# A change to a kernel

A Trainium2 kernel in raw Bass for eight cores. Each change is traced through the code before it is run; then its result is given, and at the end why.

## The inputs

From the reference program:

~~~python
D_MODEL = 1024
BATCH = 1
SEQ = 1024
DEPTH = 1
D_MIX = D_MODEL
ATTN_HEADS = 8
HEAD_DIM = 64
D_ATTN = ATTN_HEADS * HEAD_DIM
D_CONV = D_MIX - D_ATTN
CONV_GROUPS = 8
CONV_K = 31
DILATED_PATTERNS = ((128, 1), (512, 4), (2048, 16))
BLK = 128
D_FF = 2816
D_IN = 3 * D_ATTN + 2 * D_CONV
EPS = 1e-6
kernel_name = "hybrid_dilated_attn_conformer_conv_macaron"
_drawn_inputs = setup_inputs
def setup_inputs(seed: int = 0) -> dict:
    key = jax.random.key(seed)
    ks = jax.random.split(key, 20)
    L = DEPTH
    def nrm(k, shape, scale):
        return jax.random.normal(k, shape, jnp.float32) * scale
    def gain(k, shape):
        return 1.0 + 0.02 * jax.random.normal(k, shape, jnp.float32)
    return {
        "x": jax.random.normal(ks[0], (BATCH, SEQ, D_MODEL), jnp.float32),
        "ffn1_norm": gain(ks[1], (L, D_MODEL)),
        "ffn1_w_gate": nrm(ks[2], (L, D_MODEL, D_FF), D_MODEL ** -0.5),
        "ffn1_w_up": nrm(ks[3], (L, D_MODEL, D_FF), D_MODEL ** -0.5),
        "ffn1_w_down": nrm(ks[4], (L, D_FF, D_MODEL), D_FF ** -0.5),
        "mix_norm": gain(ks[5], (L, D_MODEL)),
        "w_in": nrm(ks[6], (L, D_MODEL, D_IN), D_MODEL ** -0.5),
        "q_norm": gain(ks[7], (L, HEAD_DIM)),
        "k_norm": gain(ks[8], (L, HEAD_DIM)),
        "conv_w": nrm(ks[9], (L, CONV_K, D_CONV), CONV_K ** -0.5),
        "conv_b": nrm(ks[10], (L, D_CONV), 0.02),
        "conv_ln_g": gain(ks[11], (L, D_CONV)),
        "conv_ln_b": nrm(ks[12], (L, D_CONV), 0.02),
        "w_out": nrm(ks[13], (L, D_MIX, D_MODEL), D_MIX ** -0.5),
        "ffn2_norm": gain(ks[14], (L, D_MODEL)),
        "ffn2_w_gate": nrm(ks[15], (L, D_MODEL, D_FF), D_MODEL ** -0.5),
        "ffn2_w_up": nrm(ks[16], (L, D_MODEL, D_FF), D_MODEL ** -0.5),
        "ffn2_w_down": nrm(ks[17], (L, D_FF, D_MODEL), D_FF ** -0.5),
    }
def setup_inputs(seed=0):
    import zlib
    import numpy as np
    out = dict(_drawn_inputs(seed))
    spreads = {}
    factors = {'ffn1_norm': 6.081,
     'mix_norm': 5.854,
     'q_norm': 8.0,
     'k_norm': 8.0,
     'conv_b': 29.312,
     'conv_ln_g': 47.432,
     'conv_ln_b': 56.912,
     'ffn2_norm': 7.826}
    for name, (base, spread) in spreads.items():
        noise = np.random.default_rng([zlib.crc32(name.encode()), seed]).standard_normal(out[name].shape)
        drawn = base * np.exp(spread * noise) if base else spread * noise
        out[name] = __import__('jax').numpy.asarray(drawn.astype(out[name].dtype))
    for name, factor in factors.items():
        out[name] = (out[name] * factor).astype(out[name].dtype)
    return out
~~~

## The kernel

This version passes the check below. Parts that the changes do not touch are left out, as marked.

~~~python
import concourse.bass as bass
from concourse import mybir
from contextlib import ExitStack
F32 = mybir.dt.float32
F32R = mybir.dt.float32r
ALU = mybir.AluOpType
ACT = mybir.ActivationFunctionType
AX = mybir.AxisListType
SBUF = 16512
P = 128
CORES = 8
D = 1024
SEQ = 1024
DT = D // P
FF = 2816
FT = FF // P
CHUNKS = FT // 2
HEADS, DH = 8, 64
PAIRS = HEADS // 2
ATT = HEADS * DH
# ... lines 21 to 23 left out
NQ = P
# ... lines 25 to 30 left out
Q0 = P - TAIL
C0 = Q0 - (TAPS - 1)
CONV = HALF - C0
QS = slice(Q0, Q0 + WINDOW, STRIDE)
KOFF = [0, 128, 256, 384, 512, KEYS - P]
KT = len(KOFF)
KW = KT * P
V_ORDER = [0, 1, 2, 3, 5, 4]
BOFF = [0, 128, HALF - P]
UNIT = 1024
FRONT, BACK = slice(0, UNIT // 2), slice(UNIT // 2, UNIT)
U_FFN1 = 0
U_CONV = U_FFN1 + 6 * CHUNKS
U_Q = U_CONV + 2 * PAIRS
U_K = U_Q + 4
U_V = U_K + PAIRS
U_WO = U_V + 4
U_FFN2 = U_WO + DT
UNITS = U_FFN2 + 6 * CHUNKS
# ... lines 50 to 59 stand in the diff
KH_FREED, XH_FREED = 2, 5
PLAIN = 2
PRODUCTS = ("P1", "P6", "P2", "P5", "P7", "P3", "P4")
READS = ("V", "G0", "V2", "W", "U1", "G1", "U0")
LAST_READ = {"P6": "V", "P2": "G0", "P5": "V2", "P7": "U1", "P3": "G1", "P4": "U0"}
BLOCK = UNIT // 2
BLOCKS = 18
UNIT_SLOT = (0, 2, 6, 8)
X_B11, X_B21, X_B22, X_T1, X_T2, X_T3, X_T4 = range(7)
def gate_unit(k):
    return 6 * (k // 2) + 2 * (k % 2)
def pair_slot(k):
    return 2 * (k % 2)
def a22_slot(k):
    return 4 + k % 2
def sum_slot(k, i):
    return 6 + (4 * (k - PLAIN) + 4 + ("S2", "S1", "S3", "S4").index(i)) % 6
def half_slot(j):
    return 12 + 2 * (j % 3)
# ... lines 79 to 84 left out
def down_order():
    order = []
    for c in range(CHUNKS):
        if c in (0, CHUNKS - 1):
# ... lines 89 to 93 left out
def block_hi_order():
    order = [("front", 0), ("front", 1), ("back", 0), ("back", 1), ("unit", 2), ("unit", 3), ("half", 0), ("half", 1), ("key", X_T2),
             ("key", X_T1), ("pair", PLAIN), ("s12", PLAIN), ("key", X_T3), ("s34", PLAIN), ("key", X_T4), ("a22", PLAIN)]
    for k in range(PLAIN, FT):
        new = k + 1 < FT
        order += [("pair", k + 1), ("a22", k + 1)] if new else []
        order += [("half", k - 1)] if k > PLAIN else []
        order += [("s12", k + 1), ("s34", k + 1)] if new else [("half", k)]
# ... lines 102 to 114 left out
RAW_BASE = [16 * CHUNKS] * 2 + [16 + 32 * (CHUNKS - 1)] * 2 + [32 * len(range(i, FT, 3)) for i in range(3)] + [0] * 5
def half_done(j):
    c, h = divmod(j, 2)
    return 16 * (c + 1) if c in (0, CHUNKS - 1) else 16 * c + 8 * h + 8
# ... lines 119 to 132 left out
               + [SPLIT + KH_FREED + s for s in range(XH_FREED)] + [SPLIT + 1] + [SPLIT_ORDER[(U_WO - U_CONV + i) % SPLIT] for i in range(6, 8)])
RING = [(U_FFN2 - U_CONV - IN_PLACE + i) % RAW for i in range(RAW)]
RAW_FIRST = [R_TMP] + RING + [R_H, R_H + 1]
RAW_CYCLE = [R_TMP, RING[0], RING[1], R_H + 2, RING[2], RING[3], R_H + 3, R_H, R_H + 4, R_H + 1]
def slot_tables():
    raw, split = [], []
    for n in range(UNITS):
        m = n - U_FFN2
        if n < U_CONV:
            raw.append(None)
            split.append(None)
        elif m < 0:
            raw.append(R_PLACE + n - U_CONV if n < U_CONV + IN_PLACE else (n - U_CONV - IN_PLACE) % RAW)
            split.append(SPLIT_ORDER[(n - U_CONV) % SPLIT])
        else:
            first = len(RAW_FIRST)
            raw.append(RAW_FIRST[m] if m < first else RAW_CYCLE[(m - first) % len(RAW_CYCLE)])
            split.append(FREED_ORDER[m % SPLIT_SLOTS])
    return raw, split
# ... lines 152 to 161 stand in the diff
    return U_CONV + 4 <= n < U_WO + 4
C_G = {"ffn1": 0, "proj": 8, "ffn2": 16}
C_CW = 24
C_CB = C_CW + 4 * TAPS
C_LG = C_CB + 4
C_LB = C_LG + 4
C_QG = C_LB + 4
C_KG = C_QG + 1
C_N = C_KG + 1
S_NORM, S_ROWS, S_Q, S_K, S_N3, S_MAX, S_SUM, S_INV = 0, 6, 16, 24, 72, 80, 88, 96
S_N = 104
def build(nc, xT, stream, smalls, cols_in, ident_in, table_in, out):
    ctx = ExitStack()
    with ctx:
        def at(offset, name, shape, dt=F32):
            return nc.alloc_sbuf_tensor_at(name, shape, dt, offset=SBUF + offset)
        def sem(name):
            return ctx.enter_context(nc.semaphore(name))
# ... lines 180 to 194 left out
        consts = at(210176, "consts", [P, C_N])
# ... lines 196 to 212 left out
        mh = at(134144, "mh", [P, DT, NQ], F32R)
        wl = at(138240, "wl", [P, SPLIT, UNIT], F32R)
        ml = at(171008, "ml", [P, DT, NQ], F32R)
        ql = at(175104, "ql", [P, PAIRS, NQ], F32R)
        y = at(177152, "y", [P, 4, NQ])
        ps = ctx.enter_context(nc.psum_tensor("ps", [P, 8, 512], F32))
# ... lines 219 to 225 left out
        def x_plain(d, t, hi):
            if t and d < 4:
                return flat(kh if hi else kl, 2, 4 * HALF).rearrange("p (a n) -> p a n", n=HALF)[:, d, :]
            return (xoh if hi else xol)[:, X_B22 if t else (X_B11, X_B21)[d // 4], d % 4, :]
# ... lines 230 to 243 left out
        def split_buf(n, hi):
            s = SPLIT_OF[n]
            if s < SPLIT:
                return (wh if hi else wl)[:, s, :]
            s -= SPLIT
            if s < KH_FREED:
                return flat(kh if hi else kl, 0, UNIT, s * UNIT)
            return flat(xh if hi else xl, 0, UNIT, (s - KH_FREED) * UNIT)
        def value_out(i, hi):
            buf = xh if hi else xl
# ... lines 254 to 256 left out
        def value(p, i, hi):
            buf = xh if hi else xl
            return buf[:, 4, p * P:(p + 1) * P] if i == KT - 1 else buf[:, p, i * P:(i + 1) * P]
        def pair_probs(p, hi):
            if p % 2 == 0:
                return flat(xh if hi else xl, 4, 2 * KW, ATT)
            return flat(kh if hi else kl, 0, 2 * KW, PAIRS * KEYS - 2 * KW)
        def turned_probs(n, hi):
            return pair_probs(n // 2, hi).rearrange("p (b e k) -> p b e k", e=2, k=P)[:, :, n % 2, :]
        def turned_out(n):
            return flat(ps, 2 * (n % 2), KW).rearrange("p (b k) -> p b k", k=P)
        def probs(n):
            return h[:, 4 + n, :] if n < 4 else h[:, n - 4, :]
        def score_bank(n):
            return 2 if n % 2 == 0 else 0
        def gated_hi(k, t):
            return kh[:, k % 4, th(t)]
        def gated_lo(k, t):
            return kl[:, k % 4, th(t)]
        STAT_BANK = {"ffn1": 4, "proj": 6}
        SCALE_BANK = {"ffn1": (5, 6), "proj": (7, 6)}
        TAP_BANK = 7
        def gain_in(d):
            return ps[:, (2, 6)[d // 4] + d % 2, (d % 4 // 2) * P:(d % 4 // 2 + 1) * P]
        V_BANKS = (7, 0, 7, 6, 7, 6)
        x_in = [[sem(f"x_in{t}_{d}") for d in range(4)] for t in range(2)]
        g_in = sem("g_in")
        c_in = sem("c_in")
        table_there = sem("table_there")
        front_in = [sem(f"front_in{n}") for n in range(2)]
        block_hi = sem("block_hi")
        block_lo = sem("block_lo")
        sums = sem("sums")
        t_raw = sem("t_raw")
        t1_diff = sem("t1_diff")
        products = sem("products")
        p1_read = sem("p1_read")
        product_read = sem("product_read")
        gate_done = sem("gate_done")
        act_hi = sem("act_hi")
        act_lo = sem("act_lo")
        raw_in = [sem(f"raw_in{r}") for r in range(RAW_SLOTS)]
        w_hi = sem("w_hi")
        w_lo = {"dve": sem("w_lo_dve"), "pool": sem("w_lo_pool")}
        const_ready = sem("const_ready")
        norms = {ph: {k: sem(f"{ph}_{k}") for k in
                      ("sq", "acc", "stat", "root", "inv", "kept", "spread", "scale", "along", "hi", "lo0", "lo1")}
# ... lines 304 to 321 left out
        qs = {k: sem(f"q_{k}") for k in ("done", "sq", "sum", "root", "inv", "tok", "turn", "gain", "hi", "lo")}
        ks = {k: sem(f"k_{k}") for k in ("done", "raw", "sq", "stat", "root", "inv", "spread", "turn", "norm", "hi", "lo")}
        ln = {k: sem(f"ln_{k}") for k in ("mean", "cent", "sq", "var", "root", "inv", "scaled", "out", "hi", "lo")}
# ... lines 325 to 335 left out
        pt_lo = sem("pt_lo")
# ... lines 337 to 341 left out
        n3 = {k: sem(f"n3_{k}") for k in ("res", "sq", "sum", "root", "inv", "turn", "hi", "lo")}
        f2 = {k: sem(f"f2_{k}") for k in ("gu", "silu", "mul", "turn", "hi", "lo", "down")}
# ... lines 344 to 352 left out
        def wait_used(eng, n):
# ... lines 354 to 361 left out
            elif n < U_FFN2:
                if n < U_FFN2 - 1:
# ... lines 364 to 366 left out
            else:
                for c in range(CHUNKS):
# ... lines 369 to 392 left out
        def _(sp):
            def load_unit(n):
# ... lines 395 to 400 left out
                elif n >= U_FFN2:
# ... lines 402 to 429 left out
            sp.dma_start(consts[:, :], smalls).then_inc(g_in, 16)
# ... lines 431 to 464 left out
        def _(pool):
            def lo_part(n):
                pool.wait_ge(w_hi, n - U_CONV + 1)
                pool.tensor_tensor(split_buf(n, False), raw_buf(n), split_buf(n, True).bitcast(F32),
                                   ALU.subtract).then_inc(w_lo["pool"], 1)
# ... lines 470 to 480 left out
            lo_part(U_CONV + 4)
            lo_part(U_CONV + 5)
            lo_part(U_CONV + 6)
            lo_part(U_CONV + 7)
            for p in range(PAIRS):
# ... lines 486 to 488 left out
                lo_part(U_Q + 2 * p)
                lo_part(U_Q + 2 * p + 1)
            for n in range(U_V, U_FFN2):
                if lo_by_pool(n):
                    lo_part(n)
# ... lines 494 to 498 left out
        def _(act):
            def hi_part(n):
                wait_raw(act, n)
                before = last_before(SPLIT_OF, n)
                if before is not None:
                    wait_used(act, before)
                elif SPLIT_OF[n] > SPLIT:
                    act.wait_ge(o_done, PAIRS)
                elif n >= U_FFN2:
                    act.wait_ge(s_done, HEADS)
                elif n < U_CONV + IN_PLACE:
                    wait_product(act, FT - 2, ("P2", "P3")[n - U_CONV])
                elif n < U_CONV + 6:
                    wait_product(act, FT - 1, "P4")
                else:
                    act.wait_ge(down_done, half_done(FT - 3) if n == U_CONV + 6 else 16 * CHUNKS)
                nc.scalar.activation(split_buf(n, True), raw_buf(n), ACT.Copy).then_inc(w_hi, 1)
            def norm_hi(ph, t, d):
# ... lines 517 to 519 left out
                else:
                    act.wait_ge(down_added, 16 * (CHUNKS - 1) + 8 * t + d + 1)
                g = C_G[ph] + d
                out_hi = x_plain(d, t, True) if ph == "ffn1" else xh[:, d, th(t)]
                nc.scalar.activation(out_hi, h[:, d, th(t)], ACT.Copy, scale=consts[:, g:g + 1]).then_inc(m["hi"], 1)
# ... lines 525 to 535 left out
            def norm_spread(ph, t):
                m = norms[ph]
                act.wait_ge(m["kept" if ph == "ffn1" else "inv"], t + 1)
                nc.scalar.activation((spread1 if ph == "ffn1" else spread)[:, t * 384:t * 384 + 384].rearrange("p (b c) -> p b c", c=P),
                                     sm[:, 3 * t:3 * t + 3].unsqueeze(2).to_broadcast([P, 3, P]), ACT.Copy).then_inc(m["spread"], 1)
            def norm_along(ph, t):
                m = norms[ph]
                act.wait_ge(m["scale"], t + 1)
                if ph == "proj":
                    act.wait_ge(g_scaled[t], 2 * FT - PLAIN)
                nc.scalar.activation(along[:, t, :], ps[:, SCALE_BANK[ph][t], 0:HALF], ACT.Copy).then_inc(m["along"], 1)
            act.wait_ge(const_ready, 1)
            nc.scalar.activation(eps_col[:, 1:2], eps_col[:, 0:1], ACT.Sqrt)
            for n in range(2):
                act.wait_ge(front_in[n], 16)
                nc.scalar.activation(bh[:, UNIT_SLOT[n], :], br[:, UNIT_SLOT[n], :], ACT.Copy).then_inc(block_hi, 1)
            act.wait_ge(g_in, 16)
            for d in range(DT):
                if d == 4:
                    for n in range(2):
                        act.wait_ge(raw_in[(LANE_GATE, LANE_UP)[n]], 16)
                        nc.scalar.activation(bh[:, UNIT_SLOT[n] + 1, :], br[:, UNIT_SLOT[n] + 1, :], ACT.Copy).then_inc(block_hi, 1)
# ... lines 558 to 561 left out
            for n in (2, 3):
                act.wait_ge(raw_in[(LANE_GATE, LANE_UP)[n % 2] + 1], 16)
                nc.scalar.activation(two(bh, UNIT_SLOT[n]), two(br, UNIT_SLOT[n]), ACT.Copy).then_inc(block_hi, 1)
# ... lines 565 to 567 left out
            def gate_hi_plain(k, t):
                act.wait_ge(u_read[t], k + 1)
                nc.scalar.activation(gated_hi(k, t), tmp[:, 2 + t, :], ACT.Copy).then_inc(act_hi, 1)
            def pair_hi(k):
                wait_gate_in(act, k)
                nc.scalar.activation(two(bh, pair_slot(k)), two(br, pair_slot(k)), ACT.Copy).then_inc(block_hi, 1)
            def a22_hi(k):
                wait_up_in(act, k)
                nc.scalar.activation(bh[:, a22_slot(k), :], br[:, a22_slot(k), :], ACT.Copy).then_inc(block_hi, 1)
            def sums_hi(k, group):
                first = {"s12": "S2", "s34": "S3"}[group]
                act.wait_ge(sums, 4 * (k - PLAIN) + {"s12": 2, "s34": 4}[group])
                nc.scalar.activation(two(bh, sum_slot(k, first)), two(br, sum_slot(k, first)), ACT.Copy).then_inc(block_hi, 1)
            def half_hi(j):
                act.wait_ge(raw_in[LANE_HALF + j % 3], 32 * (j // 3 + 1))
                nc.scalar.activation(two(bh, half_slot(j)), two(br, half_slot(j)), ACT.Copy).then_inc(block_hi, 1)
            def turned_hi_x(i, done):
# ... lines 585 to 589 left out
                nc.scalar.activation(xoh[:, i, :, :].rearrange("p a n -> p (a n)"), xraw[:, i, :, :].rearrange("p a n -> p (a n)"),
                                     ACT.Copy).then_inc(block_hi, 1)
# ... lines 592 to 621 left out
            for k in range(PLAIN, FT):
# ... lines 623 to 628 left out
                nc.scalar.activation(tmp[:, 0, :], ps[:, product_bank(k, "P1"), 0:HALF], ACT.Copy).then_inc(p1_read, 1)
# ... lines 630 to 642 left out
                else:
                    hi_part(U_CONV)
                    hi_part(U_CONV + 1)
# ... lines 646 to 650 left out
                nc.scalar.activation(kh[:, k % 4, :], flat(tmp, 2, KEYS), ACT.Copy).then_inc(act_hi, 1)
            hi_part(U_CONV + 2)
            hi_part(U_CONV + 3)
# ... lines 654 to 656 left out
            hi_part(U_CONV + 4)
            hi_part(U_CONV + 5)
# ... lines 659 to 662 left out
            hi_part(U_CONV + 6)
# ... lines 664 to 667 left out
            hi_part(U_CONV + 7)
            norm_along("proj", 0)
            for p in range(PAIRS):
# ... lines 671 to 675 left out
                hi_part(U_Q + 2 * p)
                hi_part(U_Q + 2 * p + 1)
                if p == 1:
# ... lines 679 to 681 left out
                    nc.scalar.activation(hq[:, :], flat(ps, 4, D), ACT.Copy).then_inc(hq_ready, 1)
# ... lines 683 to 695 left out
            def k_spread(j):
# ... lines 697 to 699 left out
                else:
                    act.wait_ge(ks["turn"], j)
                nc.scalar.activation(spread[:, :].rearrange("p (b c) -> p b c", c=DH),
                                     sm[:, k_columns(j)].unsqueeze(2).to_broadcast([P, 2 * KT, DH]), ACT.Copy).then_inc(ks["spread"], 1)
            def k_hi(j):
                act.wait_ge(ks["norm"], j + 1)
                nc.scalar.activation(kh[:, j, :], h[:, j, :], ACT.Copy).then_inc(ks["hi"], 1)
            def v_out(n):
# ... lines 708 to 710 left out
                nc.scalar.activation(value_out(i, True), ps[rows, V_BANKS[n], :].rearrange("p (a n) -> p a n", n=P),
                                     ACT.Copy, scale=sm[rows, S_ROWS + i:S_ROWS + i + 1]).then_inc(v_hi, 1)
            def exponent(n):
                act.wait_ge(s_masked, n + 1)
                nc.scalar.activation(probs(n), probs(n), ACT.Exp, bias=sm[:, S_MAX + n:S_MAX + n + 1], scale=-1.0,
# ... lines 716 to 718 left out
            nc.scalar.activation(flat(tmp, 2, ATT), ps[:, 4, :], ACT.Square, scale=sm[:, S_ROWS + KT:S_ROWS + KT + 1]).then_inc(qs["sq"], 1)
            for n in range(U_V, U_V + 4):
                hi_part(n)
            act.wait_ge(qs["sum"], 1)
            nc.scalar.activation(sm[:, S_Q:S_Q + HEADS], sm[:, S_Q:S_Q + HEADS], ACT.Sqrt, bias=eps_col[:, 0:1],
                                 scale=1.0 / DH).then_inc(qs["root"], 1)
            k_square(0)
            hi_part(U_WO)
            act.wait_ge(qs["gain"], 1)
            nc.scalar.activation(qh[:, :, :].rearrange("p a n -> p (a n)"), flat(tmp, 2, ATT), ACT.Copy).then_inc(qs["hi"], 1)
# ... lines 729 to 731 left out
            hi_part(U_WO + 1)
# ... lines 733 to 738 left out
            hi_part(U_WO + 2)
# ... lines 740 to 747 left out
            hi_part(U_WO + 3)
# ... lines 749 to 755 left out
            for k in range(4):
                nc.scalar.activation(y[:, k, :], y[:, k, :], ACT.Silu, bias=consts[:, C_LB + k:C_LB + k + 1]).then_inc(ln["out"], 1)
            act.wait_ge(ln["out"], 4)
            nc.scalar.activation(mh[:, 4:8, :], y[:, :, :], ACT.Copy).then_inc(ln["hi"], 1)
            for n in range(4):
                exponent(2 * n)
                exponent(2 * n + 1)
                if n < 3:
                    v_out(n + 2)
            v_out(5)
            def probs_hi(n):
                act.wait_ge(t_done, n + 1)
                if n >= 4:
                    act.wait_ge(o_done, n // 2 - 1)
                nc.scalar.activation(turned_probs(n, True), turned_out(n), ACT.Copy).then_inc(pt_hi, 1)
            def head_hi(n):
                p, e = n // 2, n % 2
                rows = slice(DH * e, DH * e + DH)
                act.wait_ge(o_done, p + 1)
# ... lines 775 to 791 stand in the diff
                nc.scalar.activation(spread[:, 0:512], hq[:, c * 512:(c + 1) * 512], ACT.Square,
                                     accum_out=sm[:, S_N3 + c:S_N3 + c + 1]).then_inc(n3["sq"], 1)
            act.wait_ge(n3["sum"], 1)
            nc.scalar.activation(sm[:, S_N3 + 3:S_N3 + 4], sm[:, S_N3 + 2:S_N3 + 3], ACT.Sqrt, bias=eps_col[:, 0:1],
                                 scale=1.0 / D).then_inc(n3["root"], 1)
            def turned_hi(c):
                act.wait_ge(f2["turn"], c + 1)
                if c >= 2:
                    act.wait_ge(f2["down"], 2 * (c - 1))
# ... lines 801 to 812 stand in the diff
                if c >= 2:
# ... lines 814 to 820 stand in the diff
                if lo_by_pool(n):
                    return
                dve.wait_ge(w_hi, n - U_CONV + 1)
                nc.vector.tensor_tensor(split_buf(n, False), raw_buf(n), split_buf(n, True).bitcast(F32),
                                        ALU.subtract).then_inc(w_lo["dve"], 1)
            def inverse(ph, t):
                m = norms[ph]
                c = slice(3 * t, 3 * t + 3 if ph == "ffn1" or t == 0 else S_ROWS + KT + 1)
                dve.wait_ge(m["root"], t + 1)
                nc.vector.reciprocal(sm[:, c], sm[:, c]).then_inc(m["inv"], 1)
                if ph == "ffn1":
                    dve.wait_ge(m["inv"], t + 1)
                    nc.vector.scalar_tensor_tensor(out=sm[:, c], in0=ps[:, STAT_BANK[ph], c], scalar=0.0, in1=sm[:, c],
                                                   op0=ALU.is_gt, op1=ALU.mult).then_inc(m["kept"], 1)
            def norm_lo(ph, t, d):
                m, g = norms[ph], C_G[ph] + d
                dve.wait_ge(m["hi"], 8 * t + d + 1)
                out_hi = x_plain(d, t, True) if ph == "ffn1" else xh[:, d, th(t)]
                out_lo = x_plain(d, t, False) if ph == "ffn1" else xl[:, d, th(t)]
                nc.vector.scalar_tensor_tensor(out=out_lo, in0=h[:, d, th(t)], scalar=consts[:, g:g + 1],
# ... lines 841 to 864 left out
            nc.vector.tensor_scalar(negqg[:, :], consts[:, C_QG:C_QG + 1], -(DH ** -0.5), None, ALU.mult)
# ... lines 866 to 887 left out
            def key_gain():
                dve.wait_ge(t1_diff, 1)
                for d in range(4):
                    g = C_G["ffn1"] + d
                    nc.vector.tensor_scalar(xraw[:, X_T1, d, :], xraw[:, X_T1, d, :], consts[:, g:g + 1], None, ALU.mult).then_inc(t_raw, 1)
            def key_sum(i, minus, first, t):
                for d in range(4):
                    g = C_G["ffn1"] + first + d
                    dve.wait_ge(t_raw, (0 if i == X_T2 else 4) + d + 1)
                    nc.vector.scalar_tensor_tensor(out=xraw[:, i, d, :], in0=h[:, first + d, th(t)], scalar=consts[:, g:g + 1],
# ... lines 898 to 979 left out
            for k in range(PLAIN, FT):
                n, new, parts = k - PLAIN + 1, k + 1 < FT, down_parts(k)
# ... lines 982 to 989 left out
                if new:
# ... lines 991 to 999 left out
                if new:
# ... lines 1001 to 1006 left out
                if new:
# ... lines 1008 to 1012 left out
                if new:
# ... lines 1014 to 1017 left out
                if new:
                    sums_lo(k + 1, "s34")
                else:
                    half_lo(k)
                    lo_part(U_CONV)
                    lo_part(U_CONV + 1)
# ... lines 1024 to 1031 left out
                for q in parts[3] if new else parts[3][:2]:
                    add_down(q)
                if new and k > PLAIN:
# ... lines 1035 to 1037 left out
                for q in () if new else parts[3][2:]:
                    add_down(q)
            for q in range(16):
                add_down(16 * (CHUNKS - 1) + q)
# ... lines 1042 to 1045 left out
                if q in (12, 14):
                    lo_part(U_CONV + q // 2 - 4)
# ... lines 1048 to 1057 left out
            def query_sums():
                dve.wait_ge(qs["sq"], 1)
                nc.vector.tensor_reduce(sm[:, S_Q:S_Q + HEADS], flat(tmp, 2, ATT).rearrange("p (a n) -> p a n", n=DH), AX.X,
                                        ALU.add).then_inc(qs["sum"], 1)
            def query_norm():
                dve.wait_ge(qs["root"], 1)
                nc.vector.reciprocal(sm[:, S_Q:S_Q + HEADS], sm[:, S_Q:S_Q + HEADS]).then_inc(qs["inv"], 1)
                dve.wait_ge(qs["inv"], 1)
                nc.vector.tensor_scalar(sm[:, S_Q:S_Q + HEADS], sm[:, S_Q:S_Q + HEADS], sm[:, S_ROWS + KT:S_ROWS + KT + 1], None,
                                        ALU.mult).then_inc(qs["inv"], 1)
                dve.wait_ge(qs["inv"], 2)
                nc.vector.tensor_tensor(qtok[:, :].rearrange("p (a n) -> p a n", n=DH), ps[:, 4, :].rearrange("p (a n) -> p a n", n=DH),
                                        sm[:, S_Q:S_Q + HEADS].unsqueeze(2).to_broadcast([P, HEADS, DH]), ALU.mult).then_inc(qs["tok"], 1)
# ... lines 1071 to 1076 left out
            def linear_unit(p):
                dve.wait_ge(sig_scaled, p + 1)
                dve.wait_ge(ca_done, p + 1)
                if p == 1:
                    dve.wait_ge(norms["proj"]["scale"], 2)
# ... lines 1082 to 1091 left out
            for p in range(PAIRS):
# ... lines 1093 to 1095 left out
                for k in range(TAPS):
# ... lines 1097 to 1099 left out
                    w = consts[:, C_CW + p * TAPS + k:C_CW + p * TAPS + k + 1]
                    total = ps[:, TAP_BANK, (k % 2) * NQ:(k % 2 + 1) * NQ]
                    if k < 2:
                        if p:
                            dve.wait_ge(tap_done, base)
                        nc.vector.tensor_scalar(total, src, w, consts[:, C_CB + p:C_CB + p + 1] if k == 0 else None,
# ... lines 1106 to 1117 left out
            def k_norm(j):
                dve.wait_ge(ks["turn"], j + 1)
                nc.vector.scalar_tensor_tensor(out=h[:, j, :], in0=h[:, j, :], scalar=consts[:, C_KG:C_KG + 1], in1=flat(ps, 4, KEYS),
                                               op0=ALU.mult, op1=ALU.mult).then_inc(ks["norm"], 1)
            def k_lo(j):
                dve.wait_ge(ks["hi"], j + 1)
# ... lines 1124 to 1131 left out
            def masked(n):
# ... lines 1133 to 1135 left out
                nc.vector.tensor_tensor_reduce(probs(n), flat(ps, score_bank(n), KEYS), table(), 1.0, 3e38, ALU.add, ALU.min,
                                               sm[:, S_MAX + n:S_MAX + n + 1]).then_inc(s_masked, 1)
            def normalised(n):
# ... lines 1139 to 1141 left out
                nc.vector.tensor_scalar(probs(n), probs(n), sm[:, S_INV + n:S_INV + n + 1], None, ALU.mult).then_inc(s_normed, 1)
# ... lines 1143 to 1146 left out
            dve.wait_ge(qs["turn"], 1)
            nc.vector.tensor_scalar(flat(tmp, 2, ATT), ps[:, 5, :], negqg[:, 0:1], None, ALU.mult).then_inc(qs["gain"], 1)
            dve.wait_ge(qs["hi"], 1)
# ... lines 1150 to 1165 left out
            for k in range(4):
                nc.vector.scalar_tensor_tensor(out=y[:, k, :], in0=y[:, k, :], scalar=consts[:, C_LG + k:C_LG + k + 1], in1=rstd[:, :],
# ... lines 1168 to 1177 left out
            for n in range(4):
                softmax(2 * n)
                softmax(2 * n + 1)
                if n == 0:
                    dve.wait_ge(ln["hi"], 1)
                    nc.vector.tensor_tensor(ml[:, 4:8, :], y[:, :, :], mh[:, 4:8, :].bitcast(F32), ALU.subtract).then_inc(ln["lo"], 1)
                if n < 3:
                    v_rest(n + 2)
            normalised(HEADS - 1)
            v_rest(5)
            def probs_lo(n):
                dve.wait_ge(pt_hi, n + 1)
                nc.vector.tensor_tensor(turned_probs(n, False), turned_out(n), turned_probs(n, True).bitcast(F32),
                                        ALU.subtract).then_inc(pt_lo, 1)
            def head_lo(n):
                p, e = n // 2, n % 2
                rows = slice(DH * e, DH * e + DH)
                dve.wait_ge(o_hi, 2 * p + 2)
                nc.vector.tensor_tensor(ml[rows, p, :], ps[rows, 6 + p % 2, e * P:(e + 1) * P], mh[rows, p, :].bitcast(F32),
                                        ALU.subtract).then_inc(o_lo, 1)
# ... lines 1198 to 1214 stand in the diff
            nc.vector.reciprocal(sm[:, S_N3 + 4:S_N3 + 5], sm[:, S_N3 + 3:S_N3 + 4]).then_inc(n3["inv"], 1)
            def turned_lo(c):
                s = slice(2 * (c % 2), 2 * (c % 2) + 2)
                dve.wait_ge(f2["hi"], c + 1)
# ... lines 1219 to 1230 stand in the diff
                if c >= 2:
                    dve.wait_ge(f2["turn"], c - 1)
# ... lines 1233 to 1239 stand in the diff
                                               op0=ALU.mult, op1=ALU.add).then_inc(out_ready, 1)
        @block.tensor
        def _(pe):
            def three(o, lhs_hi, lhs_lo, rhs_hi, rhs_lo, start, stop):
                nc.tensor.matmul(o, lhs_hi, rhs_hi, start=start, stop=False)
                nc.tensor.matmul(o, lhs_hi, rhs_lo, start=False, stop=False)
                return nc.tensor.matmul(o, lhs_lo, rhs_hi, start=False, stop=stop)
            def norm_stats(ph, t):
                m, bank = norms[ph], STAT_BANK[ph]
                pe.wait_ge(m["acc"], 7 * (t + 1))
                for b, o in enumerate(BOFF):
                    mm = nc.tensor.matmul(ps[:, bank, 3 * t + b:3 * t + b + 1], acc[ph][:, t, o:o + P], cols[:, 0:1], start=True, stop=True)
                if ph == "proj" and t == 1:
                    for b, o in enumerate(KOFF):
                        nc.tensor.matmul(ps[:, bank, S_ROWS + b:S_ROWS + b + 1], flat(acc[ph], 0, P, o), cols[:, 0:1], start=True, stop=True)
                    mm = nc.tensor.matmul(ps[:, bank, S_ROWS + KT:S_ROWS + KT + 1], acc[ph][:, 0, QS], cols[:, 0:1], start=True, stop=True)
                mm.then_inc(m["stat"], 1)
            def norm_scales(ph, t):
# ... lines 1258 to 1261 left out
                mm.then_inc(m["scale"], 1)
            def column(bank, n, keys, midway=None):
                width = keys.stop - keys.start
                for d in range(DT):
# ... lines 1266 to 1268 left out
                    mm = three(ps[:, bank, 0:width], split_buf(n, True)[:, c], split_buf(n, False)[:, c], xh[:, d, keys], xl[:, d, keys],
                               d == 0, d == DT - 1)
                return mm
            def plain(n, t, d):
                s = slice(d % 4 * P, (d % 4 + 1) * P)
                slot = UNIT_SLOT[n] + d // 4
                return three(ps[:, 2 * t + n % 2, 0:HALF], bh[:, slot, s], bl[:, slot, s], x_plain(d, t, True), x_plain(d, t, False),
# ... lines 1276 to 1306 left out
            def down(q):
# ... lines 1308 to 1316 left out
                for f in range(2):
                    slot = half_slot(j) + f
                    mm = three(ps[:, 4 + q % 4, 0:HALF], bh[:, slot, s], bl[:, slot, s], gated_hi(2 * c + f, t), gated_lo(2 * c + f, t),
                               f == 0, f == 1)
                mm.then_inc(down_done, 1)
            def product(k, name, slot, x):
# ... lines 1323 to 1333 left out
                for d in range(4):
                    s = slice(d * P, (d + 1) * P)
                    mm = three(ps[:, product_bank(k, name), 0:HALF], bh[:, slot, s], bl[:, slot, s], xoh[:, x, d, :], xol[:, x, d, :],
# ... lines 1337 to 1361 left out
            for q in range(16):
                down(16 * (CHUNKS - 1) + q)
            near = slice(C0, HALF)
            for p in range(PAIRS):
# ... lines 1366 to 1369 left out
                if p == 0:
                    for d in range(DT):
                        pe.wait_ge(norms["proj"]["lo0"], d + 1)
                        s = slice(d * P, (d + 1) * P)
                        for g in range(2):
                            mm = three(ps[:, bank + g, 0:CONV], split_buf(u + g, True)[:, s], split_buf(u + g, False)[:, s],
# ... lines 1376 to 1378 left out
                        if d == 2:
                            pe.wait_ge(down_added, 16 * CHUNKS)
# ... lines 1381 to 1398 left out
            for d in range(DT):
# ... lines 1400 to 1402 left out
                mm = three(ps[:, 4, :], xh[:, d, QS], xl[:, d, QS], split_buf(n, True)[:, s], split_buf(n, False)[:, s], d == 0, d == DT - 1)
# ... lines 1404 to 1425 left out
            def k_turn(j):
# ... lines 1427 to 1432 left out
                mm.then_inc(ks["turn"], 1)
# ... lines 1434 to 1438 left out
            mm.then_inc(qs["turn"], 1)
# ... lines 1440 to 1451 left out
            def v_tile(n):
# ... lines 1453 to 1461 left out
                for d in range(DT):
# ... lines 1463 to 1465 left out
                    mm = three(ps[:, V_BANKS[n], :], xh[:, d, o:o + P], xl[:, d, o:o + P], split_buf(u, True)[:, s], split_buf(u, False)[:, s],
                               d == 0, d == DT - 1)
                mm.then_inc(v_done, 1)
            def score(n):
# ... lines 1470 to 1478 left out
                for c in range(0, KEYS, 512):
                    w = min(512, KEYS - c)
                    mm = three(ps[:, score_bank(n) + c // 512, 0:w], qh[rows, p, :], ql[rows, p, :], kh[rows, p, c:c + w], kl[rows, p, c:c + w],
# ... lines 1482 to 1495 left out
            def turn(n):
                pe.wait_ge(s_normed, n + 1)
                if n < 2:
                    pe.wait_ge(s_masked, HEADS)
                else:
                    pe.wait_ge(pt_lo, n - 1)
                for b, o in enumerate(KOFF):
                    mm = nc.tensor.transpose(ps[:, 2 * (n % 2) + b // 4, (b % 4) * P:(b % 4 + 1) * P], probs(n)[:, o:o + P], ident[:, :])
                mm.then_inc(t_done, 1)
            def weighted(p):
                pe.wait_ge(pt_lo, 2 * p + 2)
                if p == 0:
                    pe.wait_ge(v_lo, KT)
                    pe.wait_ge(v_zero, 2)
                if p >= 2:
                    pe.wait_ge(o_lo, 2 * (p - 1))
                for i in range(KT):
                    s = slice(2 * i * P, 2 * (i + 1) * P)
                    mm = three(ps[:, 6 + p % 2, 0:2 * P], value(p, i, True), value(p, i, False), pair_probs(p, True)[:, s],
                               pair_probs(p, False)[:, s], i == 0, i == KT - 1)
                mm.then_inc(o_done, 1)
            def project_out(i, halves=(0, 1)):
                m, n = WO_ORDER[i], U_WO + i
                wait_lo(pe, n)
                if m >= 4:
                    pe.wait_ge(ln["lo"], 1)
                else:
                    pe.wait_ge(o_lo, 2 * (m + 1))
                if i == 0:
                    pe.wait_ge(ks["norm"], PAIRS)
                for c in halves:
                    s = slice(c * 512, (c + 1) * 512)
                    mm = three(ps[:, 4 + c, :], mh[:, m, :], ml[:, m, :], split_buf(n, True)[:, s], split_buf(n, False)[:, s],
                               i == 0, i == DT - 1)
                    if i == DT - 1:
                        mm.then_inc(wo_half, 1)
                if i < DT - 1 and halves[-1] == 1:
                    mm.then_inc(wo_done, 1)
            turn(0)
            turn(1)
            project_out(0)
            turn(2)
            project_out(1)
            turn(3)
            weighted(0)
            project_out(2)
            weighted(1)
            turn(4)
# ... lines 1544 to 1564 stand in the diff
                        pe.wait_ge(n3["lo"], d + 1)
                    n, s = gate_up_unit(c, d // 2), slice((d % 2) * 512, (d % 2 + 1) * 512)
                    if d % 2 == 0:
                        wait_lo(pe, n)
                    mm = three(ps[:, c % 2, :], mh[:, d, :], ml[:, d, :], split_buf(n, True)[:, s], split_buf(n, False)[:, s], d == 0, d == DT - 1)
                    if d % 2:
                        mm.then_inc(f2["gu"], 1)
            def turn_gated(c):
                pe.wait_ge(f2["mul"], c + 1)
                if c >= 2:
                    pe.wait_ge(f2["lo"], c - 1)
                for f in range(2):
                    mm = nc.tensor.transpose(ps[:, 2 + c % 2, f * P:(f + 1) * P], y[:, 2 * (c % 2) + f, :], ident[:, :])
                mm.then_inc(f2["turn"], 1)
            def down(c):
                pe.wait_ge(f2["lo"], c + 1)
                last = c == CHUNKS - 1
                for half, f in ((0, 0), (0, 1), (1, 0), (1, 1)) if last else ((0, 0), (1, 0), (0, 1), (1, 1)):
                    n, s = down_unit(c, f), slice(half * 512, (half + 1) * 512)
                    wait_lo(pe, n)
                    mm = three(ps[:, 6 + half, :], qh[:, 2 * (c % 2) + f, :], ql[:, 2 * (c % 2) + f, :],
                               split_buf(n, True)[:, s], split_buf(n, False)[:, s], c == 0 and f == 0, last and f == 1)
                    if (f if last else half) == 1:
                        mm.then_inc(f2["down"], 1)
# ... lines 1589 to 1596 stand in the diff
                    down(c - 1)
            turn_gated(CHUNKS - 1)
            down(CHUNKS - 1)
def kernel(**inputs):
    import numpy as np
    import concourse.bacc as bacc
    from concourse.bass_utils import run_bass_kernel_spmd
    w = {k: np.asarray(v) for k, v in inputs.items()}
    def columns(m):
        return m.reshape(DT, P, -1, P).transpose(2, 1, 0, 3).reshape(-1, P, UNIT)
    def rows(m):
        return m.reshape(DT // 2, 2, P, ATT).transpose(0, 2, 1, 3).reshape(DT // 2, P, UNIT)
    w_in = w["w_in"][0]
    g, u, d = columns(w["ffn1_w_gate"][0]), columns(w["ffn1_w_up"][0]), w["ffn1_w_down"][0].reshape(FT, P, UNIT)
    units = [x for c in range(CHUNKS) for x in (g[2 * c], u[2 * c], g[2 * c + 1], u[2 * c + 1], d[2 * c], d[2 * c + 1])]
    tiles_in = columns(w_in)
    for p in range(PAIRS):
        units += [tiles_in[16 + p], tiles_in[12 + p]]
    units += list(rows(w_in[:, 0:ATT]))
# ... lines 1616 to 1620 left out
    for c in range(CHUNKS):
# ... lines 1622 to 1634 left out
    head = np.arange(P) // DH
    cols = np.stack([np.full(P, 1.0 / D), (head == 0) / DH, (head == 1) / DH], 1).astype(np.float32)
# ... lines 1637 to 1639 left out
    for core in range(CORES):
# ... lines 1641 to 1666 left out
    for core in range(CORES):
        res[0, queries[core]] = r.results[core]["out"]
    return res
~~~

## The check

Each version is built for the chip and then run in the instruction-level simulator with its race detector on. The run must end, and the outputs must be finite and agree with the reference within bounds. A version can fail by a data race, a semaphore race, a deadlock, NaN or inf, wrong values, a read of memory that it has not written, or a refusal by the build. The simulator fills memory that was never written with NaN and refuses most reads of bytes that still belong to an earlier tile. The race detector takes semaphore waits and drains, with what follows from them, as order. Queue order serves between TensorE's matmuls and transposes, except in the row-tile case below; on another engine it does not order a compute instruction's write after an earlier compute instruction's read, whatever the distance. It also counts as data races, when nothing orders them, two engines on one PSUM bank and 32-partition quadrant, reads included; two matmuls from different row tiles of one tiling mode into one bank and quadrant; and two Pool instructions in which different Q7 cores both read or both write the same 16 partitions, the cores being counted from each operand's start partition. A wait on an engine's compute instruction covers its earlier compute instructions. Most reads of SBUF or PSUM bytes last written under another tensor's name are refused, padding included.

## Change 1, to the kernel above

~~~diff
--- before.py
+++ after.py
@@ -50,10 +50,10 @@
 WO_ORDER = [4, 5, 6, 0, 1, 7, 2, 3]
 def gate_up_unit(c, j):
     return U_FFN2 + (j if c == 0 else 6 * c - 2 + j)
-def split_before(c):
-    return min(max(6 * c + 5, 10), 6 * CHUNKS)
-def next_units(c):
-    return range(U_FFN2 + split_before(c), U_FFN2 + split_before(c + 1))
+def units_before_silu(c):
+    return range(U_FFN2 + BEFORE_TURN[c - 1] if c else AFTER_HEADS, U_FFN2 + BEFORE_SILU[c])
+def units_before_turn(c):
+    return range(U_FFN2 + BEFORE_SILU[c], U_FFN2 + BEFORE_TURN[c])
 def down_unit(c, f):
     return U_FFN2 + (6 * c + 8 + f if c < CHUNKS - 1 else 6 * CHUNKS - 2 + f)
 RAW, SPLIT = 4, 8
@@ -152,10 +152,11 @@
 RAW_OF, SPLIT_OF = slot_tables()
 HEAD_STEPS = [("probs", 0), ("probs", 1), ("weights", U_WO + 4), ("probs", 2), ("weights", U_WO + 5), ("probs", 3),
               ("weights", U_WO + 6), ("weights", U_WO + 7), ("head", 0), ("head", 1), ("weights", U_FFN2), ("head", 2), ("head", 3),
-              ("weights", U_FFN2 + 1), ("probs", 4), ("probs", 5), ("weights", U_FFN2 + 2), ("probs", 6), ("weights", U_FFN2 + 3),
-              ("weights", U_FFN2 + 4), ("head", 4), ("head", 5), ("probs", 7), ("weights", U_FFN2 + 5), ("weights", U_FFN2 + 6),
-              ("head", 6), ("head", 7)]
-AFTER_HEADS = U_FFN2 + 7
+              ("probs", 4), ("probs", 5), ("weights", U_FFN2 + 1), ("probs", 6), ("weights", U_FFN2 + 2), ("probs", 7),
+              ("weights", U_FFN2 + 3), ("head", 4), ("head", 5), ("weights", U_FFN2 + 4), ("weights", U_FFN2 + 5), ("head", 6), ("head", 7)]
+AFTER_HEADS = U_FFN2 + 6
+BEFORE_SILU = [8, 13, 20, 27] + [min(6 * c + 11, 6 * CHUNKS) for c in range(4, CHUNKS)]
+BEFORE_TURN = [10, 17, 24, 31] + [min(6 * c + 14, 6 * CHUNKS) for c in range(4, CHUNKS)]
 def last_before(table, n):
     return max((m for m in range(n) if table[m] == table[n]), default=None)
 def lo_by_pool(n):
@@ -775,17 +776,15 @@
                 nc.scalar.activation(mh[rows, p, :], ps[rows, 6 + p % 2, e * P:(e + 1) * P], ACT.Copy).then_inc(o_hi, 1)
             for step, n in HEAD_STEPS:
                 {"probs": probs_hi, "head": head_hi, "weights": hi_part}[step](n)
-            for n in range(AFTER_HEADS, U_FFN2 + split_before(0)):
-                hi_part(n)
             def gain_hi(d):
                 act.wait_ge(n3["turn"], d // 4 + 1)
                 if d % 4 >= 2:
                     act.wait_ge(n3["lo"], d - 1)
                 g = C_G["ffn2"] + d
                 nc.scalar.activation(mh[:, d, :], gain_in(d), ACT.Copy, scale=consts[:, g:g + 1]).then_inc(n3["hi"], 1)
-            for d in range(DT):
-                gain_hi(d)
             for c in range(2):
+                for d in range(4 * c, 4 * c + 4):
+                    gain_hi(d)
                 act.wait_ge(n3["res"], c + 1)
                 if c:
                     act.wait_ge(n3["sq"], 1)
@@ -801,12 +800,7 @@
                 nc.scalar.activation(qh[:, 2 * (c % 2):2 * (c % 2) + 2, :].rearrange("p a n -> p (a n)"),
                                      ps[:, 2 + c % 2, 0:256], ACT.Copy).then_inc(f2["hi"], 1)
             for c in range(CHUNKS):
-                new = next_units(c)
-                for n in new[:3]:
-                    hi_part(n)
-                if c:
-                    turned_hi(c - 1)
-                for n in new[3:]:
+                for n in units_before_silu(c):
                     hi_part(n)
                 act.wait_ge(f2["gu"], 4 * c + 4)
                 act.wait_ge(n3["inv"], 1)
@@ -814,7 +808,9 @@
                     act.wait_ge(f2["mul"], c - 1)
                 nc.scalar.activation(ysq[:, 2 * (c % 2):2 * (c % 2) + 2, :].rearrange("p a n -> p (a n)"),
                                      ps[:, c % 2, 0:256], ACT.Silu, scale=sm[:, S_N3 + 4:S_N3 + 5]).then_inc(f2["silu"], 1)
-            turned_hi(CHUNKS - 1)
+                for n in units_before_turn(c):
+                    hi_part(n)
+                turned_hi(c)
         @block.vector
         def _(dve):
             def lo_part(n):
@@ -1198,17 +1194,18 @@
             for step, n in HEAD_STEPS:
                 {"probs": probs_lo, "head": head_lo, "weights": lo_part}[step](n)
             dve.wait_ge(hq_ready, 1)
-            for c in range(2):
+            def residual(c):
                 dve.wait_ge(wo_half, c + 1)
                 s = slice(c * 512, (c + 1) * 512)
                 nc.vector.tensor_tensor(hq[:, s], ps[:, 4 + c, :], hq[:, s], ALU.add).then_inc(n3["res"], 1)
+            residual(0)
             for d in range(DT):
+                if d == 2:
+                    residual(1)
                 dve.wait_ge(n3["hi"], d + 1)
                 g = C_G["ffn2"] + d
                 nc.vector.scalar_tensor_tensor(out=ml[:, d, :], in0=gain_in(d), scalar=consts[:, g:g + 1], in1=mh[:, d, :].bitcast(F32),
                                                op0=ALU.mult, op1=ALU.subtract).then_inc(n3["lo"], 1)
-            for n in range(AFTER_HEADS, U_FFN2 + split_before(0)):
-                lo_part(n)
             dve.wait_ge(n3["sq"], 2)
             nc.vector.tensor_tensor(sm[:, S_N3 + 2:S_N3 + 3], sm[:, S_N3:S_N3 + 1], sm[:, S_N3 + 1:S_N3 + 2], ALU.add).then_inc(n3["sum"], 1)
             dve.wait_ge(n3["root"], 1)
@@ -1219,12 +1216,7 @@
                 nc.vector.tensor_tensor(ql[:, s, :].rearrange("p a n -> p (a n)"), ps[:, 2 + c % 2, 0:256],
                                         qh[:, s, :].rearrange("p a n -> p (a n)").bitcast(F32), ALU.subtract).then_inc(f2["lo"], 1)
             for c in range(CHUNKS):
-                new = next_units(c)
-                for n in new[:3]:
-                    lo_part(n)
-                if c:
-                    turned_lo(c - 1)
-                for n in new[3:]:
+                for n in units_before_silu(c):
                     lo_part(n)
                 s = slice(2 * (c % 2), 2 * (c % 2) + 2)
                 dve.wait_ge(f2["silu"], c + 1)
@@ -1233,7 +1225,9 @@
                 nc.vector.scalar_tensor_tensor(out=y[:, s, :].rearrange("p a n -> p (a n)"), in0=ps[:, c % 2, 256:512],
                                                scalar=sm[:, S_N3 + 4:S_N3 + 5], in1=ysq[:, s, :].rearrange("p a n -> p (a n)"),
                                                op0=ALU.mult, op1=ALU.mult).then_inc(f2["mul"], 1)
-            turned_lo(CHUNKS - 1)
+                for n in units_before_turn(c):
+                    lo_part(n)
+                turned_lo(c)
             for c in range(2):
                 dve.wait_ge(f2["down"], 2 * CHUNKS - 1 + c)
                 nc.vector.scalar_tensor_tensor(out=hq[:, c * 512:(c + 1) * 512], in0=ps[:, 6 + c, :], scalar=0.5, in1=hq[:, c * 512:(c + 1) * 512],
@@ -1544,21 +1538,23 @@
             turn(5)
             project_out(3)
             turn(6)
-            project_out(4)
-            weighted(2)
-            turn(7)
-            project_out(5)
-            project_out(6, (0,))
-            weighted(3)
-            project_out(6, (1,))
-            for c in range(2):
-                project_out(7, (c,))
-            pe.wait_ge(pt_lo, HEADS)
-            for c in range(2):
+            def turn_residual(c):
+                pe.wait_ge(pt_lo, HEADS)
                 pe.wait_ge(n3["res"], c + 1)
                 for d in range(4 * c, 4 * c + 4):
                     mm = nc.tensor.transpose(gain_in(d), hq[:, d * P:(d + 1) * P], ident[:, :])
                 mm.then_inc(n3["turn"], 1)
+            project_out(4)
+            turn(7)
+            weighted(2)
+            project_out(5, (0,))
+            weighted(3)
+            project_out(6, (0,))
+            project_out(5, (1,))
+            project_out(7, (0,))
+            project_out(6, (1,))
+            turn_residual(0)
+            project_out(7, (1,))
             def gate_up(c, ds):
                 for d in ds:
                     if c == 0:
@@ -1589,8 +1585,12 @@
             for c in range(CHUNKS):
                 if c >= 2:
                     pe.wait_ge(f2["mul"], c - 1)
-                gate_up(c, range(4))
-                if c:
+                if c == 0:
+                    gate_up(c, range(2))
+                    turn_residual(1)
+                    gate_up(c, range(2, 4))
+                else:
+                    gate_up(c, range(4))
                     turn_gated(c - 1)
                 gate_up(c, range(4, DT))
                 if c:
~~~

### Trace

Step 1. The hunks in order.
- Tables: `split_before`/`next_units` become `units_before_silu`/`units_before_turn`, with `BEFORE_SILU` and `BEFORE_TURN`. `HEAD_STEPS` moves `("probs", 7)` ahead of `("head", 4)`, and `AFTER_HEADS` is now U_FFN2+6.
- ACT: `gain_hi` runs four by four, each four followed by its Square. FFN2 splits are placed before Silu and before `turned_hi(c)`. Touches mh, wh, n3, f2 and w_hi.
- DVE: `residual(1)` moves inside the `gain` loop at d == 2, and `lo_part` calls mirror ACT. Touches hq, ml and bank 5.
- PE: `project_out` 5, 6 and 7 are split by halves, `turn_residual(0)` comes before `project_out(7, (1,))`, and `turn_residual(1)` lies inside `gate_up(0)`. Touches banks 0 and 2 to 7.

Step 2. Do the split output projections still accumulate correctly? Bank 4 receives i = 0..4, then 5, 6, 7. Bank 5 receives 0..4, then 5, 6, 7. Each bank starts at i == 0 and ends at i == 7. Transposes between them write banks 2 and 3 only, and weighted(3) writes bank 7, so no `first_mm` clears bank 4 or 5. `wo_half` rises for c = 0 then c = 1. `wo_done` rises only where `halves[-1] == 1`: i = 5 gives 6 and i = 6 gives 7, the order as before. The sums are right.

Step 3. Can the head steps deadlock? probs 6 needs turn(6), which waits pt_lo 5. turn(7) waits pt_lo 6, supplied by probs_lo(5). PE reaches turn(7) after project_out(4), which waits o_lo 4, and head_lo(3) comes earlier on DVE. weighted(2) waits pt_lo 6 and o_lo 2. weighted(3) waits pt_lo 8 and o_lo 4, and probs 7 precedes head 4 on both engines. project_out(6, (0,)) waits o_lo 6, from head_lo(5). project_out(7, (0,)) waits o_lo 8, from head 7 after weighted(3). The front of `FREED_ORDER` is left out; of its 15 slots the printed tail gives five xh slots, SPLIT+1, and those of WO 6 and 7 to m = 7..14. Seven slots remain for m = 0..6: those of WO 0..5 and SPLIT+0. The latest `wo_done` that m ≤ 5 can ask for is then 6, from project_out(5, (1,)), which stands before any wait for head 6. No cycle shows.

Step 4. The steady loop. Gate and up of chunk c take m up to 6c+1: 3, 7, 13. `BEFORE_SILU` starts 8, 13, 20, which is enough. turn_gated(c) follows half of gate_up(c+1), units to 6c+5, and `BEFORE_TURN` 10, 17, 24 covers 5, 11, 17. Slot reuse is m-15. For c = 2, 17..19 need units 2..4 used, and 20..23 need 5..8, where 8 is down(0), issued in PE trip 1 and needing only turned_lo(0). For c = 5, 38..40 need 23..25 (gate of 4), and 41..43 need 26, 27 (down(3), PE trip 4) and 28 (gate of 5, before silu(5)). For c = 10 both limits clamp to 66, so all units are split. ACT and DVE list the same order, so raw-slot release cannot cross.

Step 5. Can the new n3 exchange hang? turn_residual(0) waits res 1, from residual(0) on wo_half 1. ACT then does gain_hi(0), gain_hi(1), and gain_hi(2) on lo 1. DVE does lo(0), lo(1), then residual(1) on wo_half 2, from project_out(7, (1,)), which PE issues without waiting on ACT. gate_up(0, d = 0, 1) needs lo 2 and unit 0. turn_residual(1) needs res 2. gain_hi(4) needs turn 2. All advance.

Step 6. PSUM banks. turn_residual(0) writes banks 2 and 3 after pt_lo 8, so turned_out is read out. turn_residual(1) writes 6 and 7 after project_out(7, (0,)) waited o_lo 8; each head_lo waits o_hi, so both readers are done. gate_up(0) writes bank 0 after pt_lo 8. ACT on gain_in(2) waits lo 1, so DVE has left bank 2; gain_in(3) waits lo 2 for bank 3; gain_in(6) waits lo 5 for bank 6. Residual reads of banks 4 and 5 wait for their `wo_half`. Clean.

Step 7. gain_hi and its partner overwrite mh and ml, which project_out reads as its stationary operand. Is every such read finished? `project_out(i)` reads `mh[:, m, :], ml[:, m, :]` with m = WO_ORDER[i], and WO_ORDER = [4, 5, 6, 0, 1, 7, 2, 3]. Hence:
- i = 5 reads m = 7; both halves precede turn_residual(0).
- i = 6 reads m = 2; both halves precede turn_residual(0).
- i = 7 reads m = 3; half 0 precedes it, but `project_out(7, (1,))` comes after `turn_residual(0)`.

n3 turn 1 therefore covers every reader of mh[:, 0..2], but not the second read of mh[:, 3, :].

Step 8. What does gain_hi(3) wait for? `act.wait_ge(n3["turn"], 1)` and, as 3 % 4 >= 2, `act.wait_ge(n3["lo"], 2)`. lo 2 is DVE's write for d = 1. DVE's earlier work is residual(0), lo(0) and lo(1), with waits wo_half 1, hi 1 and hi 2. `residual(1)`, DVE's only wait on wo_half 2, runs at d == 2, after lo reached 2. Nothing in gain_hi(0..2) waits wo_half 2 or res 2 either, and the Square's res wait for c = 0 is 1 and comes later. So `nc.scalar.activation(mh[:, 3, :], gain_in(3), ...)` may start while the three matmuls of `project_out(7, (1,))` still read mh[:, 3, :]. Before the change both halves of i = 7 preceded every residual transpose, so turn 1 covered them.

Step 9. Does the same hold for ml? DVE writes ml[:, 3, :] at d = 3, after residual(1) waited wo_half 2, whose increment is on the last matmul of that call. That closes ml. mh[:, 4..7] wait turn 2, issued after project_out(7, (1,)), so those are closed too.

Step 10. The Square of c = 1 waits `n3["sq"]` 1 before rewriting spread, and res 2 before reading hq. hq's upper half is written by residual(1) before turn_residual(1) reads it. Both close.

Step 11. Weighing. Accumulation, slot cycles and banks hold as far as the printed lines reach; the front of `FREED_ORDER` and the loader waits are left out. The unordered pair is PE's read of mh[:, 3, :] in project_out(7, (1,)) against ACT's write in gain_hi(3). Time may well keep the values right, since two ACT/DVE exchanges separate them, but the detector counts only waits and drains, with what follows from them, and no chain of waits and no drain joins them. The forecast is a data race.

Verdict before the run: it fails with a data race (chance of passing: 4 in 100).

### Result

The version failed with a data race.

~~~text
RaceCondition: Single-core race (core 0)
WRITE(mh_82) without proper synchronization with prior op READ(mh_82) which is PE instruction #3798, but this WRITE is only synchronized with PE instructions through #3796.
Prior Instruction I-8810 :  PE Matmult out=[dt.float32@ps_set+2560:[[4096, 128], [1, 512]]] in=[dt.float32r@wl_83_set+2560:[[8192, 128], [1, 512]], dt.float32r@mh_82_set+384:[[1024, 128], [1, 128]]] start_tensor_calc=False stop_tensor_calc=False tile_size=(128, 128) tile_position=(0, 0) 
Current Instruction I-1566 : ACT Activation wait:S[n3_lo]>=2 out=[dt.float32r@mh_82_set+384:[[1024, 128], [1, 128]]] in=[dt.float32@ps_set+1664:[[4096, 128], [1, 128]], 0, dt.float32@consts_64_set+19:[[162, 128], [1, 1]], 0] func=ActivationFunctionType.Copy  update:S[n3_hi]++1
~~~

## Trying a fix

Steps 7 and 8 found this fault: `mh_82_set+384` is mh[:, 3, :], #3798 is a bank 5 matmul (`ps_set+2560`) of `project_out(7, (1,))`, and I-1566 is `gain_hi(3)`, synchronized only through #3796. It needs `wo_half` 2; the other mh columns are covered.

~~~diff
--- before.py
+++ after.py
@@ -781,4 +781,6 @@
                 if d % 4 >= 2:
                     act.wait_ge(n3["lo"], d - 1)
+                if d == 3:
+                    act.wait_ge(wo_half, 2)
                 g = C_G["ffn2"] + d
                 nc.scalar.activation(mh[:, d, :], gain_in(d), ACT.Copy, scale=consts[:, g:g + 1]).then_inc(n3["hi"], 1)
~~~

The second `wo_half` increment sits on the last matmul of `project_out(7, (1,))`, so waiting for it covers #3798 and its neighbours. PE reaches that call after `turn_residual(0)`, which needs only `residual(0)` and earlier work, so the wait on ACT closes no cycle. The count ends at 2. The remaining risk is a second fault that this race hid, in the slot order or loader waits whose lines are left out; the printed order looks sound. Chance of passing: 88 in 100.

The patched version passed the check.

The pass confirms that the one wait removes the reported race and closes no cycle in the simulator; the patched version was not run on a chip. It cures the fault and keeps the split halves. It gives up some overlap: `gain_hi(3)`, and the Square behind it on ACT, can no longer start before `project_out(7, (1,))` is done. By the code, a wait for n3 res 2 in the same place should also serve (not run), but would bring in DVE's addition too.

## Why change 1 failed

A slice that another engine reads may be overwritten only by an instruction that waits, directly or through other instructions, order after all of its earlier readers; the check takes waits and drains, with what follows from them, as order. Before the change turn 1 supplied this, being raised after both halves of i = 7. The Trainium skill's architecture overview says that engines run in parallel unless a semaphore joins them, so a chip has the same hazard; two ACT/DVE exchanges probably hide it in time (not run).

The trace in hindsight. The trace reached the real cause. One detail of step 8 is false: of the three matmuls that `three` issues, only the first two read `mh[:, 3, :]`; the third reads `ml[:, 3, :]`. The race stands all the same. Step 2's "banks 2 and 3 only" holds from `project_out(5, (0,))` on; over the whole accumulation turn(2), turn(4) and turn(6) also write banks 0 and 1, which leaves banks 4 and 5 alone as well. Step 4's formula 6c+1 does not hold for chunk 0, where `gate_up_unit` gives j itself and so goes up to 3; the listed 3, 7, 13 are right. Steps 7 and 8 decided it.

Recounted and correct: o_lo 4, 6 and 8 for i = 4, 6, 7; unit limits 8, 13, 20 and 10, 17, 24; reuse at m-15, with 41..43 needing 26..28; banks 2 and 3 for gains 0 to 3. Step 9's closure of ml holds, since `residual(1)` precedes d = 2 on DVE.

Step 3 rests in part on the left-out front of `FREED_ORDER` and on the wait lines of `wait_used`. Its bound of `wo_done` 6 is not enough for m = 0 to 3: `project_out(5, (1,))` stands behind `project_out(6, (0,))`, which waits for head 5, and those four splits precede head 5 on ACT and DVE. They must ask for a lower count or for none, which the printed lines do not show. The patched version keeps the order of every engine's instructions and adds one wait, so its pass settles the deadlock doubt of steps 3 to 5 for the simulator.

To carry over. When one of two halves of a projection is moved past a signal that another engine waits on, list each slice the later half still reads, and check that the waits ahead of each overwriting instruction, its own or those that they bring in from other engines, reach that half's last read of the slice, not only the signal before it.
